# A change to a kernel

A Trainium2 kernel in raw Bass. Each change is traced through the code before it is run; then its result is given, and at the end why.

## The inputs

From the reference program:

~~~python
D_MODEL = 1024
BATCH = 1
SEQ = 256
DEPTH = 1
CTX_LEN = 256
GRID_W = 64
GDN_HEADS = 8
GDN_DK = 64
GDN_DV = 64
SSD_HEADS = 8
SSD_HEADDIM = 64
SSD_GROUPS = 2
SSD_STATE = 128
CONV_W = 5
CHUNK = 64
N_EXPERTS = 32
TOP_K = 4
D_EXPERT = 1024
SWIGLU_LIMIT = 7.0
SWIGLU_ALPHA = 1.702
MOE_BLOCK = 256
EPS = 1e-6
GDN_QK = GDN_HEADS * GDN_DK
GDN_V = GDN_HEADS * GDN_DV
GDN_CONV_CH = 2 * GDN_QK + GDN_V
GDN_COLS = GDN_CONV_CH + GDN_V + 4 * GDN_HEADS
SSD_INNER = SSD_HEADS * SSD_HEADDIM
SSD_BC = SSD_GROUPS * SSD_STATE
SSD_CONV_CH = SSD_INNER + 2 * SSD_BC
SSD_COLS = SSD_CONV_CH + SSD_INNER + 2 * SSD_HEADS
IN_COLS = GDN_COLS + SSD_COLS
D_MIX = GDN_V + SSD_INNER
kernel_name = "hybrid_gdn_ssd_moe_diffusion_layer"
~~~

The reference program's inputs, by name, type and shape:

~~~text
x: float32 [1, 256, 1024]
c: float32 [1, 1024]
ctx: float32 [1, 256, 1024]
c_ctx: float32 [1024]
w_ada: float32 [1, 1024, 6144]
b_ada: float32 [1, 6144]
norm_pre_mix: float32 [1, 1024]
norm_post_mix: float32 [1, 1024]
norm_pre_ffn: float32 [1, 1024]
norm_post_ffn: float32 [1, 1024]
w_in: float32 [1, 1024, 3632]
gdn_conv_w: float32 [1, 5, 1536]
gdn_A_log: float32 [1, 2, 8]
gdn_dt_bias: float32 [1, 2, 8]
gdn_norm_w: float32 [1, 64]
ssd_conv_w: float32 [1, 5, 1024]
ssd_conv_b: float32 [1, 1024]
ssd_A_log: float32 [1, 2, 8]
ssd_dt_bias: float32 [1, 2, 8]
ssd_D: float32 [1, 8]
ssd_norm_w: float32 [1, 512]
w_out: float32 [1, 1024, 1024]
w_router: float32 [1, 1024, 32]
b_router: float32 [1, 32]
w_gate: float32 [1, 32, 1024, 1024]
b_gate: float32 [1, 32, 1024]
w_up: float32 [1, 32, 1024, 1024]
b_up: float32 [1, 32, 1024]
w_down: float32 [1, 32, 1024, 1024]
b_down: float32 [1, 32, 1024]
~~~

## The kernel

This version passes the check below. Parts that the changes do not touch are left out, as marked.

~~~python
from contextlib import ExitStack
import concourse.bass as bass
from concourse import mybir
F32 = mybir.dt.float32
BF16 = mybir.dt.bfloat16
I32 = mybir.dt.int32
ALU = mybir.AluOpType
ACT = mybir.ActivationFunctionType
AX = mybir.AxisListType
P = 128
D = 1024
KT = D // P
CTX = SEQ = 256
ROWS, GRID_W = 4, 64
H = 8
C = 64
NT = 4
# ... lines 18 to 26 left out
LEVELS = (2, 4, 8, 16, 32)
# ... lines 28 to 34 left out
FM = ([("k", i, True) for i in range(4)] + [("q", i, False) for i in range(4)]
      + [("v", i, True) for i in range(4)] + [("xs", i, True) for i in range(4)]
      + [("b", i, True) for i in range(2)] + [("c", i, False) for i in range(2)])
NFM = len(FM)
NKQ = 8
TURNED = []
for _i in range(NKQ, NFM):
    if FM[_i][0] in ("v", "xs", "b"):
        TURNED.append(_i)
    if NKQ + 2 <= _i < NKQ + 6:
# ... lines 45 to 50 stand in the diff
    for name, n in (("ident", 128), ("pick", 2), ("eps", 1), ("lnq", 1), ("zero", 1),
                    ("tri", 256), ("neg", 256), ("same", 128), ("row", 256),
                    ("qmask", 5 * 256), ("rowb", 128),
                    ("before", 128), ("ones", 128), ("slots", 128), ("iota32", 32),
                    ("eye96", 32)):
        CONSTS[name] = (at, n)
# ... lines 57 to 59 left out
NFIRST = CONSTS["tri"][0]
# ... lines 61 to 65 left out
class Lane:
# ... lines 67 to 72 left out
    def mark(self, *step):
        self.n += 1
        if step:
            key = (self.name,) + step
            assert self.book.new.get(key, (self.sem_name,))[0] == self.sem_name, step
            self.book.new[key] = (self.sem_name, self.n)
        return self.sem, 1
    def own(self):
        return self.sem, self.n if self.turn is None else self.turn * self.per + self.n
    def at(self, who, *step, back=0, turn=None):
        name, value = self.book.old.get((who,) + step) or self.book.new.get((who,) + step) or (f"{who}_dry", 1)
        assert self.book.dry or (who,) + step in self.book.old, (who, step)
        if name in self.book.per_old:
            value = ((self.turn if turn is None else turn) - back) * self.book.per_old[name] + value
        return self.sems(name), value
# ... lines 88 to 94 left out
def view(ap, *dims):
    names = "abcdef"[:len(dims)]
    if len(dims) == 1:
        return ap
    return ap.rearrange(f"p ({' '.join(names)}) -> p {' '.join(names)}",
                        **{n: d for n, d in zip(names[:-1], dims[:-1])})
def lay_out_sbuf():
    at = {}
    def put(base, *items):
        for name, n in items:
            assert name not in at
            at[name] = (base, n)
            base += n
        assert base <= ARENA, (base, items)
        return base
# ... lines 110 to 113 left out
    g = put(ops, ("ada", 2 * 4096), ("modp", 4 * 512), ("modq", 512), ("nrm", 6 * 512), ("wsm", 384))
    late = ops + 14336
    assert g <= late
    put(late, ("xmT", KT * 768), ("win", 3 * 1024), ("pad", 2 * 520), ("conv", 2 * 512), ("xh", D), ("sc", 256))
    g = put(ops, ("MT", 2 * 2048), ("attnT", 2048), ("DT", 4 * 512))
    assert g == at["modp"][0]
    g = put(g, ("X0", 1024), ("XT0", 1024), ("Q", 1024), ("XTf", 2048), ("Xn", 512), ("Tn", 512))
    assert g == late
    put(g, ("kdS", 4096), ("US", 4096), ("WT", 2048), ("keG", 4 * 512))
    free = CONSTS["qmask"][0]
# ... lines 124 to 130 stand in the diff
    at["ahead1"] = (at["h"][0], 4096)
    e = put(e, ("ahead0", 4096), ("ring", PIECES * 4096))
    assert at["ahead2"][0] + 4096 == at["h"][0] and at["ahead1"][0] + 4096 == at["route"][0]
    put(at["ring"][0] + 3 * 4096, ("wout", KT * D), ("yt", 4 * 512), ("mixT", KT * 256))
    assert at["wout"][0] >= at["O"][0] + 1024 and at["yt"][0] >= at["kdS"][0] + 8192
    e = put(CONSTS["tri"][0], ("bst", D), ("b_part01", D), ("wr", 256))
    assert e <= CONSTS["before"][0]
    put(CONSTS["tri"][0], ("hid", 4 * 512))
    put(CONSTS["tri"][0], ("passed", BLOCKS * 32))
# ... lines 140 to 144 left out
AT = lay_out_sbuf()
def layer_program(nc, book, x, ctx, consts, cc, b_ada, w_ada, wfm, wz, wsm, cols, small, wrow, w_out, w_router,
                  w_gate, w_up, w_down, b_gate, b_up, b_down, out):
    stack = ExitStack()
    with stack:
        arena = stack.enter_context(nc.sbuf_tensor("arena", [P, ARENA], F32))
        intab = stack.enter_context(nc.sbuf_tensor("intab", [1, 112], I32))
        ps = [stack.enter_context(nc.psum_tensor(f"bank{i}", [P, 512], F32))[:, :] for i in range(8)]
# ... lines 153 to 157 left out
        def area(name, lo=0, n=None):
            base, size = AT[name]
            n = size - lo if n is None else n
            assert lo + n <= size, name
            return arena[:, base + lo:base + lo + n]
        def const(name, lo=0, n=None):
            base, size = CONSTS[name]
            return area("const", base + lo, size - lo if n is None else n)
        ident = const("ident")
# ... lines 167 to 169 left out
        eye64, eye32, group = area("eye64"), area("eye32"), area("group")
        qmask = view(const("qmask"), 5, 2, 128)
# ... lines 172 to 178 left out
        dskip, gnw = area("small", 64, 8), area("small", 72, 64)
# ... lines 180 to 186 left out
        zs = view(area("z"), 4, 512)
# ... lines 188 to 239 left out
        MT = view(area("MT"), 2, 32, C)
        X0, XT0, Q = (view(area(n), 2, 16, 32) for n in ("X0", "XT0", "Q"))
        XTf = view(area("XTf"), 32, C)
        Xn, Tn = (view(area(n), 16, 32) for n in ("Xn", "Tn"))
        keG = view(area("keG"), 4, H, C)
        WT = [view(area("WT", 1024 * t, 1024) if t < 2 else area("kT", 1024 * (t - 2), 1024), 4, 2, 128) for t in range(NT)]
        attnT = view(area("attnT"), 2, 2, H, C)
        Z8, Y8 = (view(area(n), 4, 8, 8) for n in ("Z8", "Y8"))
# ... lines 248 to 253 stand in the diff
        tric = view(area("tric"), 2, C)
        steps = ([view(area("attnT", 512 * G, 512), H, C) for G in range(4)] + [view(area("Q", 512 * G, 512), H, C) for G in range(2)]
# ... lines 256 to 262 stand in the diff
        SSt = view(area("Q"), 2, 512)
        mix = view(area("mix"), 2, D)
# ... lines 265 to 269 left out
        dskip_eye = area("XT0", 512, 512)
# ... lines 271 to 345 left out
        def _(sp):
# ... lines 347 to 390 left out
            for i in range(3, NFM):
# ... lines 392 to 396 left out
                    load_ada(use)
            L.stage("proj")
# ... lines 399 to 405 stand in the diff
            load("wout0", wout[:, 0:4], w_out_v[:, 0:4])
            for m, b in enumerate((b_gate, b_up, b_down)):
# ... lines 408 to 414 left out
            def piece(n, first, expert):
                m, c = order[n]
                place = (PIECES * first + n) % PLACES
                src = halves[m][bass.ds(expert, 1), c].rearrange("e p n -> p (e n)")
                sp.dma_start(places[place], src).then_inc(sems(f"in_place{place}"), 16)
# ... lines 420 to 472 left out
        def _(pe):
# ... lines 474 to 510 left out
            def z_of(m, t, half):
# ... lines 512 to 516 left out
                base = 256 + 256 * m + 128 * t
# ... lines 518 to 522 left out
            def small_products():
# ... lines 524 to 527 left out
                for part in range(2):
                    for k in range(KT):
                        g = k % 4
                        dst = view(ps[2 + part][32 * g:32 * g + 32, :], 2, 256)
# ... lines 532 to 580 left out
            def fm(i):
# ... lines 582 to 587 left out
                for k in range(KT):
# ... lines 589 to 592 left out
                    dst = ps[i % 2][:, 0:512 if both else 256]
                    if both:
                        dst = view(dst, 2, 256)
# ... lines 596 to 599 left out
            def norms():
                for i in range(NKQ):
# ... lines 602 to 605 left out
                    bk = ps[(2, 6, 4, 5)[i % 4]]
                    mm(bk[:, 0:w], const("same"), norm_of(i), start=True, stop=True).then_inc(*L.mark("ssq", i))
            def turn(i):
# ... lines 609 to 612 left out
                src = kT[:, j] if kind == "k" else bT[:, j] if kind == "b" else conv[:, i % 2]
# ... lines 614 to 624 left out
            def gram(t):
                if t == 3:
                    pe.wait_ge(*L.at("dve", "rel", 5))
                first = gram_bank[t]
# ... lines 629 to 678 left out
            L.stage("delta")
            def unit(b, u):
                return b[:, 128 * u:128 * u + 128]
# ... lines 682 to 702 stand in the diff
                pe.wait_ge(*L.at("dve", "Q", b))
                for u in range(16):
                    for d in range(2):
                        for hh in range(2):
                            r = quarter(2 * hh + d)
                            last = mm(ps[4 + b][r, 32 * u:32 * u + 32], XT0[r, d, u, :], Q[r, d, u, :], start=True, stop=True)
                last.then_inc(*L.mark("XQ", b))
                if b == 0:
                    pe.wait_ge(*L.at("dve", "MT", 5))
                for d in range(2):
                    for u in range(16):
                        for i in range(4):
                            r = quarter(i)
                            last = mm(ps[6 + d][r, 32 * u:32 * u + 32], Q[r, d, u, :], XT0[r, d, u, :], start=True, stop=True)
                last.then_inc(*L.mark("QX", b))
            def last_product(b):
                pe.wait_ge(*L.at("act", "Xn", b))
                for u in range(16):
                    for d in range(2):
                        other = slice(32 - 32 * d, 64 - 32 * d)
                        for hh in range(2):
                            from_, to = quarter(2 * hh + d), quarter(2 * hh + 1 - d)
                            last = mm(ps[4 + b][to, 32 * u:32 * u + 32], MT[from_, b, 16 * d + u, other], Xn[from_, u, :],
                                      start=True, stop=True)
                last.then_inc(*L.mark("T", b))
# ... lines 728 to 735 stand in the diff
                        for hh in range(2):
                            from_, to = quarter(2 * hh + 1 - d), quarter(2 * hh + d)
# ... lines 738 to 752 stand in the diff
                            for par in range(2):
                                for half in range(2):
                                    r = slice(64 * half, 64 * half + 64)
                                    last = mm(ps[half][64 * par:64 * par + 64, 256 * d + 64 * hp:256 * d + 64 * hp + 64],
                                              keG[r, 2 * (t % 2) + d, 2 * hp + par, :], XTf[r, 16 * d + 8 * (t % 2) + 2 * hp + par, :],
# ... lines 758 to 765 stand in the diff
                                last = mm(ps[2 + d][r, 64 * head:64 * head + 64], XTf[r, 16 * d + 8 * (t % 2) + head, :],
                                          v_tm[r, t, 64 * head:64 * head + 64], start=True, stop=True)
# ... lines 768 to 777 stand in the diff
                    for half in range(2):
                        r = slice(64 * half, 64 * half + 64)
                        last = mm(bk[r, 64 * head:64 * head + 64], gA[r, 2 + t, ch:ch + 1].broadcast_to([64, 64]),
# ... lines 781 to 786 stand in the diff
                            r = slice(64 * half, 64 * half + 64)
                            tokens = slice(128 * t + 64 * half, 128 * t + 64 * half + 64)
                            last = mm(ps[7][r, 64 * (2 * t + g):64 * (2 * t + g) + 64],
                                      bT[:, g, 256 + 128 * t + 64 * half:320 + 128 * t + 64 * half], cT[:, g, tokens], start=True, stop=True)
                last.then_inc(*L.mark("cb"))
            def ssd_input(n, d):
                t, half = divmod(step_of(n, d), 2)
# ... lines 794 to 801 left out
            pe.wait_ge(*L.at("act", "pad", NFM - 1))
# ... lines 803 to 805 left out
            level_p(0)
# ... lines 807 to 809 left out
            gram(3)
            pe.wait_ge(*L.at("dve", "rel", 7))
# ... lines 812 to 827 stand in the diff
            pe.wait_ge(*L.at("dve", "srel", 1))
            for n in range(8):
                if n:
                    pe.wait_ge(*L.at("dve", "S", n))
                    for head in range(H):
                        hp, par = divmod(head, 2)
                        r = slice(64 * par, 64 * par + 64)
                        for d in range(2):
                            t, half = divmod(step_of(n, d), 2)
# ... lines 837 to 852 left out
                pe.wait_ge(*L.at("pool", "kdS", 1 if n < 4 else 3))
# ... lines 854 to 1085 left out
        def _(act):
            L = lane("act")
            f = nc.scalar.activation
            def xt_out(t, ks, step):
# ... lines 1090 to 1092 left out
                base = {2: 256, 3: 384, 0: 0, 1: 128}[t]
                for k in ks:
                    src = ps[xt_bank[t][k // 4]][:, (k % 4) * 128:(k % 4) * 128 + 128]
# ... lines 1096 to 1153 left out
            def silu_of(i):
# ... lines 1155 to 1157 left out
                dst = {"k": kT, "q": qT, "b": bT, "c": cT}[kind][:, j] if kind in "kqbc" else conv[:, i % 2, 0:w]
                f(dst, conv[:, i % 2, 0:w], ACT.Silu).then_inc(*L.mark("silu", i))
            def turned_of(i):
# ... lines 1161 to 1163 left out
                dst = {"k": k_tm, "v": v_tm, "xs": xs_tm, "b": b_tm}[kind][:, :, 128 * j:128 * j + 128]
                f(dst, view(ps[4 + n % 2][:, :], 4, 128), ACT.Copy).then_inc(*L.mark("turned", i))
            for i in range(NFM + 1):
                if i < NFM:
# ... lines 1168 to 1171 left out
                    f(pad[:, i % 2, 0:w, 2:258], view(ps[i % 2][:, 0:256 * w], w, 256) if both
                      else ps[i % 2][:, 0:256].rearrange("p (a b) -> p a b", a=1), ACT.Copy).then_inc(*L.mark("pad", i))
                    if i <= NKQ + 1:
                        silu_of(i)
                if i == NKQ + 1:
                    for m in range(NKQ):
                        act.wait_ge(*L.at("pe", "ssq", m))
                        bk = ps[(2, 6, 4, 5)[m % 4]]
                        f(norm_of(m), bk[:, 0:512 if FM[m][2] else 256], ACT.Ln, bias=const("eps")).then_inc(*L.mark("ln", m))
# ... lines 1181 to 1193 left out
                if ADA_AT <= i < ADA_AT + 8:
# ... lines 1195 to 1198 left out
                    f(modq, ps[3][:, :], ACT.Copy).then_inc(*L.mark("mod", use))
                if NKQ + 1 < i < NFM:
# ... lines 1201 to 1205 left out
            act.nop().then_inc(*L.mark("end", "proj"))
            barrier(act, L, "proj")
# ... lines 1208 to 1228 stand in the diff
                    for half in range(2):
                        f(WT[t][:, :, :, 64 * half:64 * half + 64].rearrange("p h d c -> p d h c"), view(ps[half][:, :], 2, 4, C),
                          ACT.Copy, scale=-1.0).then_inc(*L.mark("WT", t))
                    if b == 0:
                        for d in range(2):
                            act.wait_ge(*L.at("pe", "U", 2 * t + d))
                            for half in range(2):
                                r = slice(64 * half, 64 * half + 64)
                                f(US[r, step_of(2 * t + half, d)], ps[2 + d][r, :], ACT.Copy).then_inc(*L.mark("U", 2 * t + d))
            def ssd_decay(G):
                act.wait_ge(*L.at("dve", "srel", G))
                f(sM[:, G], sM[:, G], ACT.Exp).then_inc(*L.mark("sDT", G))
            def ssd_steps(G):
                t, d = divmod(G, 2)
                act.wait_ge(*L.at("dve", "smt", G))
                for head in range(H):
                    f(sM[:, G, head], sM[:, G, head], ACT.Copy,
                      scale=sp_[:, 2 + t, 16 + 8 * d + head:17 + 8 * d + head]).then_inc(*L.mark("sM", G))
            def ssd_weigh(t, d):
                act.wait_ge(*L.at("pool", "wss"))
                act.wait_ge(*L.at("pe", "W", 3))
                for head in range(H):
                    f(xw[1][:, t - 2, d, head, :], xs_tm[:, t, 64 * head:64 * head + 64], ACT.Copy,
                      scale=wss[:, t, 8 * d + head:8 * d + head + 1]).then_inc(*L.mark("xw", t, d))
# ... lines 1253 to 1261 stand in the diff
            ssd_weigh(2, 0)
            for d in range(2):
                act.wait_ge(*L.at("pe", "BX", 0, d))
                f(SSt[:, d], ps[2 + d][:, :], ACT.Copy).then_inc(*L.mark("SS", 1, d))
            ssd_decay(2)
            ssd_weigh(3, 1)
            ssd_decay(3)
# ... lines 1269 to 1274 left out
            for t in range(2):
                act.wait_ge(*L.at("dve", "Oss", t))
                f(ssq[:, 8 * t:8 * t + 8], ngrp[:, t, 0:8], ACT.Sqrt, scale=1.0 / C, bias=const("eps")).then_inc(*L.mark("Or", t))
            act.wait_ge(*L.own())
            L.stage("ssd")
            def mixed_out(m, t):
                act.wait_ge(*L.at("pe", "mixT", m, t))
                src = view(ps[1][:, :], 4, 128)
                if m == 0:
                    f(mixT[:, 0:4, 128 * t:128 * t + 128], src, ACT.Copy).then_inc(*L.mark("mixT", m, t))
                else:
                    for k in range(4):
                        dst = mixT[:, 4 + k, :].rearrange("p (r w) -> p w r", r=ROWS)[:, 32 * t:32 * t + 32, :]
                        f(dst, src[:, k].rearrange("p (w r) -> p w r", r=ROWS), ACT.Copy).then_inc(*L.mark("mixT", m, t))
            def y_root(t):
                act.wait_ge(*L.at("dve", "Yss", t))
                f(newt[:, t, 13:15], ngrp[:, t, 0:2], ACT.Sqrt, scale=1.0 / 256, bias=const("eps")).then_inc(*L.mark("Yr", t))
            mixed_out(0, 0)
            act.wait_ge(*L.at("pe", "rcols"))
            f(rcols, view(ps[4][:, 0:32], 2, KT, 2)[:, :, :, 0], ACT.Copy).then_inc(*L.mark("rcols"))
# ... lines 1295 to 1383 left out
        def _(dve):
# ... lines 1385 to 1448 left out
            def xt_out(t, ks, step):
                dve.wait_ge(*L.at("pe", "xT", t))
                j, base = (0, 128 * t) if t >= 2 else (1, 128 * t)
                for k in ks:
                    src = ps[xt_bank[t][k // 4]][:, (k % 4) * 128:(k % 4) * 128 + 128]
                    v.tensor_scalar(xmT[:, k, base:base + 128], src, a1[:, k, j:j + 1], modc[:, k, j:j + 1], ALU.mult, ALU.add).then_inc(*L.mark(step, t))
            def modulation(half):
# ... lines 1456 to 1458 left out
                dst = modc.rearrange("p (s k) j -> p s k j", s=2)[:, :, four]
                src = view(ps[2 + half][:, 0:32], 2, 8, 2)[:, :, four]
# ... lines 1461 to 1510 left out
            def conv_of(i):
# ... lines 1512 to 1517 left out
                dst = conv[:, i % 2, 0:n].rearrange("p (a b) -> p a b", a=w)
                for tap in range(5):
                    src = pad[:, i % 2, 0:w, tap:tap + 256]
# ... lines 1521 to 1546 left out
            def couple(G):
# ... lines 1548 to 1551 left out
                for par in range(2):
                    bk, DT_ = ps[gram_bank[t] + par], DTs[G][:, par:8:2]
                    if t >= 2:
                        v.tensor_tensor(attnT[:, t - 2, d, par:8:2], view(bk[:, 256:512], 4, C), DT_, ALU.mult).then_inc(*L.mark())
                    u = 16 * d + 8 * t_in
                    src = bk[:, 256:512] if t == 1 else bk[:, 0:256]
                    v.tensor_tensor(MT[:, b, u + par:u + 8:2], view(src, 4, C), DT_, ALU.mult).then_inc(*L.mark("MT", G))
            def pack_blocks(b):
                dve.wait_ge(*L.own())
                packed = view(area("tmp", 512, 512), 32, 16)
# ... lines 1562 to 1568 stand in the diff
                dve.wait_ge(*L.own())
                v.transpose(view(area("tmp", 0, 512), 16, 32), packed.rearrange("p u c -> p c u")).then_inc(*L.mark())
            def solve_rows(b):
# ... lines 1572 to 1586 left out
                for i in range(2, 8):
                    t_ = view(area("tmp", 0, 4 * i * i), 4, i, i)
                    dve.wait_ge(*L.own())
                    v.tensor_tensor(t_, Y8[:, :, 0:i, 0:i].rearrange("p b j k -> p b k j"),
                                    Z8[:, :, i, 0:i].unsqueeze(2).broadcast_to([P, 4, i, i]), ALU.mult).then_inc(*L.mark())
                    dve.wait_ge(*L.own())
                    v.tensor_reduce(Y8[:, :, i, 0:i], t_, AX.X, ALU.add).then_inc(*L.mark())
            def solve_corner(b):
                t_ = view(area("tmp"), 2, 8, 8, 8)
                dve.wait_ge(*L.own())
                for j in range(2):
                    v.tensor_tensor(t_[:, j], Y8[:, 2 * j].rearrange("p j k -> p k j").unsqueeze(2).broadcast_to([P, 8, 8, 8]),
                                    Z21[:, j].unsqueeze(1).broadcast_to([P, 8, 8, 8]), ALU.mult).then_inc(*L.mark())
                dve.wait_ge(*L.own())
                v.tensor_reduce(T1.rearrange("p a b c -> p (a b c)"), view(area("tmp"), 128, 8), AX.X, ALU.add).then_inc(*L.mark())
                dve.wait_ge(*L.own())
                for j in range(2):
                    v.tensor_tensor(t_[:, j], Y8[:, 2 * j + 1].unsqueeze(2).broadcast_to([P, 8, 8, 8]),
                                    T1[:, j].unsqueeze(1).broadcast_to([P, 8, 8, 8]), ALU.mult).then_inc(*L.mark())
            def solve_whole(b):
                t_ = view(area("tmp"), 2, 8, 8, 8)
                dve.wait_ge(*L.own())
                for j in range(2):
# ... lines 1610 to 1612 left out
                    v.tensor_reduce(Ysym[:, j, 8:16, 0:8], t_[:, j], AX.X, ALU.add).then_inc(*L.mark())
                dve.wait_ge(*L.own())
                for j in range(2):
                    v.tensor_copy(Ysym[:, j, 0:8, 8:16], Ysym[:, j, 8:16, 0:8].rearrange("p r k -> p k r")).then_inc(*L.mark("Ysym", b))
            def spread_inverses(b):
                src = view(area("tmp", 0, 512), 32, 16)
# ... lines 1619 to 1627 stand in the diff
                        v.tensor_tensor(dst[:, d].rearrange("p u (b c) -> p u b c", b=2),
                                        src[:, 16 * d:16 * d + 16, :].unsqueeze(2).broadcast_to([P, 16, 2, 16]),
                                        m_.rearrange("p (b c) -> p b c", b=2).unsqueeze(1).broadcast_to([P, 16, 2, 16]),
                                        ALU.mult).then_inc(*L.mark(step, b))
# ... lines 1632 to 1643 stand in the diff
                if ADA_AT < i <= ADA_AT + 8:
                    row_out(i - ADA_AT + 3)
                if i == 2:
                    dve.wait_ge(*L.at("pe", "cum"))
                    for d in range(2):
                        for t in range(NT):
# ... lines 1650 to 1654 left out
                    dve.wait_ge(*L.at("act", "lnb"))
                    v.tensor_tensor(Gs, Gc[:, :, 0:16], lnb, ALU.add).then_inc(*L.mark("Gs"))
                if i == NKQ + 2:
# ... lines 1658 to 1664 stand in the diff
                if i == SOLVE_AT + 1:
                    decay(2)
                    decay(3)
# ... lines 1668 to 1684 left out
            def quarter(i):
                return slice(32 * i, 32 * i + 32)
            for G in range(4, 8):
                decay(G)
            level(0)
            for G in range(4, 8):
                couple(G)
            pack_blocks(1)
            solve_rows(1)
# ... lines 1694 to 1705 stand in the diff
                cb = view(ps[7][:, 128 * (G // 2):128 * (G // 2) + 128], 2, C).unsqueeze(2).broadcast_to([P, 2, 4, C])
                s_ = sM[:, G].rearrange("p (g h) c -> p g h c", g=2)
                v.tensor_tensor(s_, s_, cb, ALU.mult).then_inc(*L.mark("smt", G))
            def ssd_state(n, d):
                dve.wait_ge(*L.at("pe", "BX", n, d))
# ... lines 1711 to 1720 stand in the diff
                ssd_couple(G)
            for n in range(4):
                t, d = divmod(n, 2)
                dve.wait_ge(*L.at("pe", "U", 4 + n))
                for half in range(2):
                    r = slice(64 * half, 64 * half + 64)
                    v.tensor_copy(US[r, step_of(4 + 2 * t + half, d)], ps[2 + n % 2][r, :]).then_inc(*L.mark("U", 4 + n))
            for n in range(8):
                if n:
                    dve.wait_ge(*L.at("pe", "WS", n))
                    if n < 4:
                        dve.wait_ge(*L.at("act", "U", 3))
# ... lines 1733 to 1747 left out
                        v.tensor_copy(nxt[:, 256 * d:256 * d + 256], ps[4 + d][:, 0:256]).then_inc(*L.mark("S", 1))
# ... lines 1749 to 1752 left out
                        v.tensor_tensor(nxt[:, c_], Se[:, n % 2, c_], ps[4 + d][:, 0:256], ALU.add).then_inc(*L.mark("S", n + 1))
# ... lines 1754 to 1762 left out
            def read_out(t):
# ... lines 1764 to 1766 left out
                for d in range(2):
                    for par in range(2):
                        e_ = eG[:, 2 + t, 8 * d + par:8 * d + 8:2].unsqueeze(2).broadcast_to([P, 4, C])
                        dst = (o_ if d == 0 else tmp).rearrange("p (a b c) -> p a b c", a=4, b=2)[:, :, par, :]
# ... lines 1771 to 1939 left out
            v.tensor_copy(intab[0:1, 111:112], extra[0:1, 0:1]).then_inc(*L.mark("first"))
# ... lines 1941 to 2050 left out
        def _(pool):
            L = lane("pool")
            g_ = nc.gpsimd
            L.stage("proj")
            for half, step in enumerate(("xmTA", "xmT")):
                pool.wait_ge(*L.at("act", step, 2))
                pool.wait_ge(*L.at("dve", step, 3))
                for r in range(ROWS):
                    four = slice(4 * half, 4 * half + 4)
                    dst = xmT[:, four, 512:768].rearrange("p k (w r) -> p k w r", r=ROWS)[:, :, :, r]
# ... lines 2061 to 2068 left out
                g_.tensor_copy(eye64[r], ident[r, 64 * half:64 * half + 64]).then_inc(*L.mark("eye64"))
# ... lines 2070 to 2072 left out
            g_.tensor_tensor(eye32, eye64[:, 0:32], eye64[:, 32:64], ALU.add).then_inc(*L.mark("eye32"))
# ... lines 2074 to 2087 left out
            g_.tensor_scalar(own[:, 2], own[:, 2], 1.5, None, ALU.mult).then_inc(*L.mark())
            for d in range(2):
                pool.wait_ge(*L.own())
                g_.tensor_tensor(mX[:, d], own[:, 1 - d], mQ[:, d], ALU.add).then_inc(*L.mark())
                pool.wait_ge(*L.own())
                g_.tensor_tensor(mX[:, d], mX[:, d], own[:, 2], ALU.subtract).then_inc(*L.mark("masks"))
            for i in range(NKQ):
                kind, j, both = FM[i]
                src = {"k": kT, "q": qT}[kind][:, j]
                pool.wait_ge(*L.at("act", "silu", i))
                pool.wait_ge(*L.own())
                g_.tensor_tensor(norm_of(i), src, src, ALU.mult).then_inc(*L.mark("sq", i))
            def start_decay(G):
# ... lines 2101 to 2103 left out
                g_.tensor_tensor(DTs[G], reach[:, d].unsqueeze(1).broadcast_to([P, H, C]),
                                 Gs[:, t, 8 * d:8 * d + 8].unsqueeze(2).broadcast_to([P, H, C]), ALU.subtract).then_inc(*L.mark("NG", G))
            def steps_of(G):
                t, d = divmod(G, 2)
                pool.wait_ge(*L.own())
                g_.tensor_tensor(steps[G], tric[:, d].unsqueeze(1).broadcast_to([P, H, C]),
                                 gA[:, t, 8 * d:8 * d + 8].unsqueeze(2).broadcast_to([P, H, C]), ALU.mult).then_inc(*L.mark("steps", G))
# ... lines 2111 to 2115 left out
            for i in range(NKQ):
                kind, j, both = FM[i]
                dst = {"k": kT, "q": qT}[kind][:, j]
                pool.wait_ge(*L.at("act", "rn", i))
                pool.wait_ge(*L.own())
                g_.tensor_tensor(dst, dst, norm_of(i), ALU.mult).then_inc(*L.mark("kT", i))
            pool.wait_ge(*L.at("dve", "row", 11))
            pool.wait_ge(*L.own())
# ... lines 2124 to 2129 stand in the diff
            pool.wait_ge(*L.at("dve", "eglb"))
            for par in range(2):
                r = slice(64 * par, 64 * par + 64)
                for c_ in range(8):
                    for d in range(2):
                        pool.wait_ge(*L.own())
                        g_.tensor_copy(eglS[r, step_of(c_, d), d], eglb[r, c_ % 2, c_ // 2, 8 * d + par:8 * d + 8:2]).then_inc(*L.mark("eglS"))
# ... lines 2137 to 2144 left out
            def keg(G):
                t, d = divmod(G, 2)
                if G >= 4:
                    pool.wait_ge(*L.at("pe", "W", G // 2 - 2))
# ... lines 2149 to 2162 stand in the diff
                    g_.tensor_tensor(view(kdS[:, 2 * t + d], H, C), view(k_tm[:, t], H, C),
                                     ekdb[:, t, 8 * d:8 * d + 8].unsqueeze(2).broadcast_to([P, H, C]), ALU.mult).then_inc(*L.mark("kdS", t))
# ... lines 2165 to 2177 stand in the diff
                pool.wait_ge(*L.own())
                g_.tensor_tensor(sM[:, G], negc[:, d].unsqueeze(1).broadcast_to([P, H, C]),
# ... lines 2180 to 2194 stand in the diff
                g_.tensor_tensor(view(dskip_eye, H, C)[r], ident[r, 64 * half:64 * half + 64].unsqueeze(1).broadcast_to([64, H, C]),
                                 dskip[r].unsqueeze(2).broadcast_to([64, H, C]), ALU.mult).then_inc(*L.mark())
            def skip(t):
                pool.wait_ge(*L.at("act", "sM", 2 * t))
                pool.wait_ge(*L.own())
                s_ = sM[:, 2 * t].rearrange("p h c -> p (h c)")
                g_.tensor_tensor(s_, s_, dskip_eye, ALU.add).then_inc(*L.mark("skip", t))
            def ssd_fade(n, d):
# ... lines 2203 to 2206 left out
                g_.tensor_tensor(view(state_of(n + 1)[:, d], H, C), view(state_of(n)[:, d], H, C), e_, ALU.mult).then_inc(*L.mark("SSe", n, d))
            fades = {1: ((1, 0), (1, 1)), 2: ((2, 0),), 3: ((2, 1),), 4: ((3, 0),), 5: ((3, 1), (4, 0)),
                     6: ((4, 1), (5, 0), (5, 1), (6, 0), (6, 1))}
            for n in range(1, 7):
# ... lines 2211 to 2214 left out
                g_.tensor_tensor(view(Se[:, n % 2], 8, C), view(cur, 8, C), e_, ALU.mult).then_inc(*L.mark("Se", n))
# ... lines 2216 to 2224 left out
            g_.tensor_tensor(wrs, wr, rcols[:, 0].unsqueeze(2).broadcast_to([P, KT, 32]), ALU.mult).then_inc(*L.mark("wrs"))
# ... lines 2226 to 2228 left out
            g_.tensor_tensor(b_all, b_all, b_rt, ALU.add).then_inc(*L.mark("b_all"))
# ... lines 2230 to 2277 left out
def constants(np):
# ... lines 2279 to 2287 left out
    def level(n, d, c, s):
        if d:
            c, s = s, c
        block = (c // (2 * n) == s // (2 * n)) & (c % (2 * n) >= n) & (s % (2 * n) < n)
        return (c == s) * 1.0 - block
# ... lines 2293 to 2307 left out
~~~

## The check

Each version is built for the chip and then run in the instruction-level simulator with its race detector on. The run must end, and the outputs must be finite and agree with the reference within bounds. A version can fail by a data race, a semaphore race, a deadlock, NaN or inf, wrong values, a read of memory that it has not written, or a refusal by the build. The simulator fills memory that was never written with NaN and refuses most reads of bytes that still belong to an earlier tile.

## Change 1, to the kernel above

~~~diff
--- before.py
+++ after.py
@@ -45,6 +45,7 @@
         TURNED.append(_i - NKQ - 2)
 ADA_AT = 1
 SOLVE_AT = 11
+GROUP_ORDER = (0, 2, 1, 3)
 CONSTS = {}
 def _const_layout():
     at = 0
@@ -124,7 +125,12 @@
     free = put(free, ("Z21", 128), ("T1", 128), ("own", 96), ("mX", 64), ("mQ", 64), ("tric", 128), ("eye64", 64), ("eye32", 32), ("group", 4))
     assert free <= CONSTS["qmask"][0] + 256 * LEVELS.index(16)
     put(CONSTS["qmask"][0] + 256 * LEVELS.index(32), ("negc", 128), ("negs", 128))
+    put(CONSTS["qmask"][0] + 256 * LEVELS.index(16), ("blocks", 128), ("edge", 32), ("off", 4))
     put(at["x"][0], ("tmp", 1024), ("Ysym", 512), ("Z8", 256), ("Y8", 256))
+    put(at["X0"][0], ("inv_t", 2048))
+    put(at["US"][0] + 2048, ("inv", 2048))
+    put(at["kdS"][0] + 2048, ("down", 2048))
+    assert at["XT0"][0] == at["X0"][0] + 1024
     put(at["Xn"][0], ("O", 1024))
     e = put(keep, ("mix", 2 * D), ("h", 2 * D), ("hT", KT * 256), ("route", 1500), ("bias", 3 * 512), ("hp", 3 * D))
     at["ahead2"] = (at["rows"][0] + 2 * D, 4096)
@@ -248,6 +254,8 @@
         Z21, T1 = (view(area(n), 2, 8, 8) for n in ("Z21", "T1"))
         Ysym = view(area("Ysym"), 2, 16, 16)
         mX, mQ = (view(area(n), 2, 32) for n in ("mX", "mQ"))
+        blocks, edge, off = view(area("blocks"), 2, 4, 16), view(area("edge"), 2, 16), area("off")
+        inv_t, inv, down = (view(area(n), 32, C) for n in ("inv_t", "inv", "down"))
         kdS, US = view(area("kdS"), 8, 512), view(area("US"), 8, 512)
         S, Sx, Se = view(area("MT", 0, 2048), 4, 512), area("XT0", 0, 512), view(area("X0"), 2, 512)
         sM = DT
@@ -256,7 +264,6 @@
                  + [view(area(n), H, C) for n in ("Xn", "Tn")])
         g_bank = (6, 7, 6, 7, 0, 1, 4, 5)
         gram_bank = (2, 2, 6, 0)
-        p_bank = (2, 6)
         DTs = [DT[:, G] for G in range(4)] + [view(area("XTf", 512 * G, 512), H, C) for G in range(4)]
         xw = [view(area("MT", 2048, 2048), 2, 2, H, C), view(area("keG"), 2, 2, H, C)]
         SS = [view(area(n, lo, 1024), 2, 512) for n, lo in (("XTf", 0), ("XTf", 1024), ("k_tm", 0), ("k_tm", 1024))]
@@ -399,7 +406,7 @@
             sp.wait_ge(*L.own())
             sp.nop().then_inc(*L.mark("end", "proj"))
             barrier(sp, L, "proj")
-            sp.wait_ge(*L.at("dve", "XT0", 1))
+            sp.wait_ge(*L.at("dve", "inv", GROUP_ORDER[3]))
             load("x", xin, x.rearrange("(t p) d -> p t d", p=P))
             w_out_v = w_out.rearrange("(k p) n -> p k n", p=P)
             sp.wait_ge(*L.at("pe", "KV", 6))
@@ -682,21 +689,17 @@
             def quarter(i):
                 return slice(32 * i, 32 * i + 32)
             def level_p(b):
-                if b == 0:
-                    pe.wait_ge(*L.at("dve", "MT", 3))
-                    pe.wait_ge(*L.at("pool", "eye32"))
-                    for d in range(2):
-                        mm(ps[2 + d], ident, eye32.unsqueeze(1).broadcast_to([P, 16, 32]), start=True, stop=False)
-                else:
-                    pe.wait_ge(*L.at("pool", "unit", 7))
-                    pe.wait_ge(*L.at("act", "XTd", 0))
+                pe.wait_ge(*L.at("dve", "MT", 3))
+                pe.wait_ge(*L.at("pool", "eye32"))
+                for d in range(2):
+                    mm(ps[2 + d], ident, eye32.unsqueeze(1).broadcast_to([P, 16, 32]), start=True, stop=False)
                 pe.wait_ge(*L.at("dve", "X0", b))
                 for d in range(2):
                     for u in range(16):
                         for i in range(4):
                             r = quarter(i)
-                            last = mm(ps[p_bank[b] + d][r, 32 * u:32 * u + 32], MT[r, b, 16 * d + u, 32 * (i % 2):32 * (i % 2) + 32],
-                                      X0[r, d, u, :], start=b == 1, stop=b == 1 or u == 15)
+                            last = mm(ps[2 + d][r, 32 * u:32 * u + 32], MT[r, b, 16 * d + u, 32 * (i % 2):32 * (i % 2) + 32],
+                                      X0[r, d, u, :], start=False, stop=u == 15)
                 last.then_inc(*L.mark("P", b))
             def level_x(b):
                 pe.wait_ge(*L.at("dve", "XT0", b))
@@ -728,8 +731,6 @@
             def last_level(b):
                 pe.wait_ge(*L.at("act", "Tn", b))
                 pe.wait_ge(*L.at("act", "XTd", b))
-                if b:
-                    pe.wait_ge(*L.at("dve", "XTd", b))
                 for u in range(16):
                     for d in range(2):
                         other = slice(32 - 32 * d, 64 - 32 * d)
@@ -738,15 +739,31 @@
                             last = mm(ps[4 + b][to, 32 * u:32 * u + 32], Tn[from_, u, :], XTf[from_, 16 * d + u, other],
                                       start=True, stop=True)
                 last.then_inc(*L.mark("XTo", b))
+            def downward(n, g):
+                if n == 0:
+                    pe.wait_ge(*L.at("dve", "inv_t", g))
+                    pe.wait_ge(*(L.at("act", "WT", 1) if g < 2 else L.at("act", "U", 3)))
+                elif n == 1:
+                    pe.wait_ge(*L.at("dve", "inv", g))
+                    pe.wait_ge(*L.at("dve", "down", g))
+                else:
+                    pe.wait_ge(*L.at("dve", "whole", n - 1, g))
+                for u in range(8 * g, 8 * g + 8):
+                    for half in range(2):
+                        r = slice(64 * half, 64 * half + 64)
+                        last = mm(ps[g][r, 64 * (u % 8):64 * (u % 8) + 64], (down[r, u, :] if n else MT[r, 1, u, :]),
+                                  (inv_t, inv, XTf, XTf)[n][r, u, :], start=True, stop=True)
+                last.then_inc(*L.mark("down", n, g))
             def solved(b):
-                pe.wait_ge(*L.at("act", "XTo", b))
-                if b:
-                    pe.wait_ge(*L.at("dve", "XTo", 1))
-                else:
+                if b == 0:
+                    pe.wait_ge(*L.at("act", "XTo", b))
                     pe.wait_ge(*L.at("dve", "MT", 7))
                 for t in range(2 * b, 2 * b + 2):
                     pe.wait_ge(*L.at("pool", "keG", 2 * t + 1))
-                    if t:
+                    if b:
+                        for g in (0, 1) if t == 2 else (2, 3):
+                            pe.wait_ge(*L.at("dve", "whole", 3, GROUP_ORDER[g]))
+                    if t in (1, 3):
                         pe.wait_ge(*L.at("act", "WT", t - 1))
                     for d in range(2):
                         for hp in range(4):
@@ -758,8 +775,8 @@
                                               start=True, stop=True)
                     last.then_inc(*L.mark("W", t))
                     for d in range(2):
-                        if t:
-                            pe.wait_ge(*L.at("act" if t <= 2 else "dve", "U", 2 * t - 2 + d))
+                        if t in (1, 3):
+                            pe.wait_ge(*L.at("act" if t == 1 else "dve", "U", 2 * t - 2 + d))
                         for head in range(H):
                             for half in range(2):
                                 r = slice(64 * half, 64 * half + 64)
@@ -768,10 +785,8 @@
                         last.then_inc(*L.mark("U", 2 * t + d))
             def ssd_decay(G):
                 t, d = divmod(G, 2)
-                bk = ps[(6, 4, 6, 6)[G]]
-                if G == 1:
-                    pe.wait_ge(*L.at("act", "XTo", 0))
-                elif G:
+                bk = ps[(6, 5, 6, 6)[G]]
+                if G > 1:
                     pe.wait_ge(*L.at("dve", "srel", (0, 2)[G - 2]))
                 for head in range(H):
                     ch = 16 + 8 * d + head
@@ -781,6 +796,7 @@
                                   tri[r, d, 64 * half:64 * half + 64], start=True, stop=True)
                 last.then_inc(*L.mark("sG", G))
             def ssd_gram():
+                pe.wait_ge(*L.at("act", "silu", NFM - 1))
                 for t in range(2):
                     for g in range(2):
                         for half in range(2):
@@ -812,16 +828,13 @@
             level_x(0)
             last_product(0)
             last_level(0)
+            ssd_gram()
+            ssd_decay(0)
             solved(0)
-            level_p(1)
-            level_x(1)
-            last_product(1)
-            last_level(1)
-            pe.wait_ge(*L.at("act", "XTd", 1))
-            pe.wait_ge(*L.at("dve", "XTd", 1))
-            ssd_decay(0)
+            for n in range(4):
+                for g in GROUP_ORDER:
+                    downward(n, g)
             ssd_decay(1)
-            ssd_gram()
             solved(1)
             pe.wait_ge(*L.at("act", "WT", 3))
             pe.wait_ge(*L.at("dve", "U", 7))
@@ -1208,21 +1221,21 @@
             L.stage("delta")
             def quarter(i):
                 return slice(32 * i, 32 * i + 32)
-            def inverses(b):
-                act.wait_ge(*L.at("pe", "XQ", b))
-                f(Xn, view(ps[4 + b][:, :], 16, 32), ACT.Copy).then_inc(*L.mark("Xn", b))
-                act.wait_ge(*L.at("pe", "QX", b))
+            def inverses():
+                act.wait_ge(*L.at("pe", "XQ", 0))
+                f(Xn, view(ps[4][:, :], 16, 32), ACT.Copy).then_inc(*L.mark("Xn", 0))
+                act.wait_ge(*L.at("pe", "QX", 0))
                 act.wait_ge(*L.at("pool", "XTf"))
-                for d in range(1 if b else 2):
+                for d in range(2):
                     for i in range(4):
                         r = quarter(i)
-                        f(XTf[r, 16 * d:16 * d + 16, 32 * (i % 2):32 * (i % 2) + 32], view(ps[6 + d][r, :], 16, 32), ACT.Copy).then_inc(*L.mark("XTd", b))
-                act.wait_ge(*L.at("pe", "T", b))
-                f(Tn, view(ps[4 + b][:, :], 16, 32), ACT.Copy, scale=-1.0).then_inc(*L.mark("Tn", b))
-                act.wait_ge(*L.at("pe", "XTo", b))
-                for hh, d in ((0, 0), (0, 1), (1, 0), (1, 1)) if b == 0 else ((0, 0), (0, 1)):
+                        f(XTf[r, 16 * d:16 * d + 16, 32 * (i % 2):32 * (i % 2) + 32], view(ps[6 + d][r, :], 16, 32), ACT.Copy).then_inc(*L.mark("XTd", 0))
+                act.wait_ge(*L.at("pe", "T", 0))
+                f(Tn, view(ps[4][:, :], 16, 32), ACT.Copy, scale=-1.0).then_inc(*L.mark("Tn", 0))
+                act.wait_ge(*L.at("pe", "XTo", 0))
+                for hh, d in ((0, 0), (0, 1), (1, 0), (1, 1)):
                     r = quarter(2 * hh + d)
-                    f(XTf[r, 16 * d:16 * d + 16, 32 - 32 * d:64 - 32 * d], view(ps[4 + b][r, :], 16, 32), ACT.Copy).then_inc(*L.mark("XTo", b))
+                    f(XTf[r, 16 * d:16 * d + 16, 32 - 32 * d:64 - 32 * d], view(ps[4][r, :], 16, 32), ACT.Copy).then_inc(*L.mark("XTo", 0))
             def solutions(b):
                 for t in range(2 * b, 2 * b + 2):
                     act.wait_ge(*L.at("pe", "W", t))
@@ -1253,9 +1266,8 @@
             f(ssq[:, 0:1], const("eps"), ACT.Exp).then_inc(*L.mark())
             for G in range(4, 8):
                 decays(G)
-            inverses(0)
+            inverses()
             solutions(0)
-            inverses(1)
             ssd_decay(0)
             ssd_decay(1)
             solutions(1)
@@ -1562,7 +1574,7 @@
                 for g in range(4):
                     src, of = MT[:, b, :, 16 * g:16 * g + 16], group[:, g:g + 1]
                     if g == 0:
-                        v.tensor_scalar(packed, src, of, None, ALU.mult).then_inc(*L.mark())
+                        v.tensor_scalar(packed, src, of, None, ALU.mult).then_inc(*L.mark("first", b))
                     else:
                         dve.wait_ge(*L.own())
                         v.scalar_tensor_tensor(out=packed, in0=src, scalar=of, in1=packed, op0=ALU.mult, op1=ALU.add).then_inc(*L.mark("packed", b))
@@ -1619,9 +1631,17 @@
                 dve.wait_ge(*L.own())
                 v.transpose(src.rearrange("p u c -> p c u"), area("Ysym").rearrange("p (u c) -> p c u", c=16)).then_inc(*L.mark("turned", b))
                 dve.wait_ge(*L.at("pool", "masks"))
+                dve.wait_ge(*L.own())
                 if b:
-                    dve.wait_ge(*L.at("pe", "QX", b - 1))
-                dve.wait_ge(*L.own())
+                    dve.wait_ge(*L.at("pe", "QX", 0))
+                    dve.wait_ge(*L.at("pool", "blocks"))
+                    for dst, step in ((inv_t, "inv_t"), (inv, "inv")):
+                        for g in GROUP_ORDER:
+                            m_ = blocks[:, g // 2 if step == "inv_t" else 1 - g // 2]
+                            v.tensor_tensor(dst[:, 8 * g:8 * g + 8].rearrange("p u (b c) -> p u b c", b=4),
+                                            src[:, 8 * g:8 * g + 8, :].unsqueeze(2).broadcast_to([P, 8, 4, 16]),
+                                            m_.unsqueeze(1).broadcast_to([P, 8, 4, 16]), ALU.mult).then_inc(*L.mark(step, g))
+                    return
                 for dst, step in ((X0, "X0"), (XT0, "XT0")):
                     for d in range(2):
                         m_ = mX[:, d if step == "X0" else 1 - d]
@@ -1632,12 +1652,15 @@
             def level(b):
                 dve.wait_ge(*L.at("pe", "P", b))
                 for d in range(2):
-                    v.tensor_tensor(Q[:, d], view(ps[p_bank[b] + d][:, :], 16, 32), mQ[:, d].unsqueeze(1).broadcast_to([P, 16, 32]), ALU.mult).then_inc(*L.mark("Q", b))
-            def inverses(b):
-                dve.wait_ge(*L.at("pe", "QX", b))
-                for i in range(4):
-                    r = quarter(i)
-                    v.tensor_copy(XTf[r, 16:32, 32 * (i % 2):32 * (i % 2) + 32], view(ps[7][r, :], 16, 32)).then_inc(*L.mark("XTd", b))
+                    v.tensor_tensor(Q[:, d], view(ps[2 + d][:, :], 16, 32), mQ[:, d].unsqueeze(1).broadcast_to([P, 16, 32]), ALU.mult).then_inc(*L.mark("Q", b))
+            def downward(n, g):
+                us = slice(8 * g, 8 * g + 8)
+                dve.wait_ge(*L.at("pe", "down", n, g))
+                if n == 0:
+                    v.tensor_tensor(down[:, us].rearrange("p u (b c) -> p u b c", b=4), view(ps[g][:, :], 8, 4, 16),
+                                    off.unsqueeze(1).unsqueeze(3).broadcast_to([P, 8, 4, 16]), ALU.mult).then_inc(*L.mark("down", g))
+                else:
+                    v.tensor_tensor(XTf[:, us], view(ps[g][:, :], 8, C), inv[:, us], ALU.add).then_inc(*L.mark("whole", n, g))
             for i in range(NFM + 1):
                 if i < NFM:
                     conv_of(i)
@@ -1658,7 +1681,7 @@
                     dve.wait_ge(*L.at("pe", "eglb"))
                     v.tensor_copy(eglb.rearrange("p a b c -> p (a b c)"), ps[6][:, 256:512]).then_inc(*L.mark("eglb"))
                     dve.wait_ge(*L.at("pool", "eye64"))
-                    v.tensor_reduce(group, eye64.rearrange("p (g c) -> p g c", g=4), AX.X, ALU.add).then_inc(*L.mark())
+                    v.tensor_reduce(group, eye64.rearrange("p (g c) -> p g c", g=4), AX.X, ALU.add).then_inc(*L.mark("group"))
                 if i == SOLVE_AT:
                     decay(0)
                     decay(1)
@@ -1694,12 +1717,14 @@
             solve_corner(1)
             solve_whole(1)
             spread_inverses(1)
-            level(1)
-            inverses(1)
+            dve.wait_ge(*L.own())
+            for n in range(4):
+                for g in GROUP_ORDER:
+                    downward(n, g)
             def ssd_rel(G):
                 dve.wait_ge(*L.at("pe", "sG", G))
                 dve.wait_ge(*L.at("pool", "sNG", G))
-                v.tensor_tensor(sM[:, G], view(ps[(6, 4, 6, 6)[G]][:, :], H, C), sM[:, G], ALU.add).then_inc(*L.mark("srel", G))
+                v.tensor_tensor(sM[:, G], view(ps[(6, 5, 6, 6)[G]][:, :], H, C), sM[:, G], ALU.add).then_inc(*L.mark("srel", G))
             def ssd_couple(G):
                 dve.wait_ge(*L.at("act", "sDT", G))
                 dve.wait_ge(*L.at("pe", "cb"))
@@ -1711,10 +1736,6 @@
                 dve.wait_ge(*L.at("pool", "SSe", n, d))
                 dst = state_of(n + 1)[:, d]
                 v.tensor_tensor(dst, dst, ps[2 + d][:, :], ALU.add).then_inc(*L.mark("SS", n + 1, d))
-            dve.wait_ge(*L.at("pe", "XTo", 1))
-            for hh, d in ((1, 0), (1, 1)):
-                r = quarter(2 * hh + d)
-                v.tensor_copy(XTf[r, 16 * d:16 * d + 16, 32 - 32 * d:64 - 32 * d], view(ps[5][r, :], 16, 32)).then_inc(*L.mark("XTo", 1))
             for G in range(2):
                 ssd_rel(G)
             for G in range(2):
@@ -2124,6 +2145,13 @@
             g_.memset(area("Y8"), 0.0).then_inc(*L.mark())
             pool.wait_ge(*L.own())
             g_.memset(view(area("Y8"), 4, 64)[:, :, 0:64:9], 1.0).then_inc(*L.mark("Y8"))
+            pool.wait_ge(*L.at("dve", "group"))
+            g_.tensor_tensor(edge, mX[:, :, 0:16], mX[:, :, 16:32], ALU.add).then_inc(*L.mark())
+            g_.tensor_scalar(off, group, -1.0, None, ALU.add).then_inc(*L.mark())
+            for d in range(2):
+                pool.wait_ge(*L.own())
+                g_.tensor_tensor(blocks[:, d], edge[:, d].unsqueeze(1).broadcast_to([P, 4, 16]),
+                                 group.unsqueeze(2).broadcast_to([P, 4, 16]), ALU.mult).then_inc(*L.mark("blocks"))
             pool.wait_ge(*L.at("act", "ekd"))
             pool.wait_ge(*L.own())
             g_.tensor_tensor(ekdb, ekd[:, :, 0:16], beta, ALU.mult).then_inc(*L.mark())
@@ -2149,14 +2177,6 @@
                 pool.wait_ge(*L.own())
                 g_.tensor_tensor(keG[:, G % 4], view(k_tm[:, t], H, C),
                                  eG[:, t, 8 * d:8 * d + 8].unsqueeze(2).broadcast_to([P, H, C]), ALU.mult).then_inc(*L.mark("keG", G))
-            def unit_diagonal(G):
-                t, d = divmod(G, 2)
-                u = MT[:, t // 2, 16 * d + 8 * (t % 2):16 * d + 8 * (t % 2) + 8]
-                pool.wait_ge(*L.at("dve", "packed", G // 4))
-                for half in range(2):
-                    pool.wait_ge(*L.own())
-                    g_.affine_select(out=u, in_=u, compare_op=ALU.not_equal, fill=1.0, base=-64 * half,
-                                     pattern=[[0, H], [-1, C]], channel_multiplier=1).then_inc(*L.mark("unit", G))
             def last_decays(t):
                 for d in range(2):
                     pool.wait_ge(*L.own())
@@ -2165,13 +2185,14 @@
             for G in range(4):
                 keg(G)
             pool.wait_ge(*L.at("dve", "MT", 7))
+            pool.wait_ge(*L.at("dve", "first", 1))
             pool.wait_ge(*L.own())
             g_.memset(area("XTf"), 0.0).then_inc(*L.mark("XTf"))
-            pool.wait_ge(*L.at("dve", "XT0", 1))
+            pool.wait_ge(*L.at("dve", "inv", GROUP_ORDER[3]))
+            for t in range(2):
+                last_decays(t)
             for G in range(4, 8):
-                unit_diagonal(G)
-            for t in range(NT):
-                last_decays(t)
+                keg(G)
             for G in range(4):
                 t, d = divmod(G, 2)
                 pool.wait_ge(*L.at("dve", "MT", 4 + G))
@@ -2180,15 +2201,16 @@
                                  Gc[:, 2 + t, 16 + 8 * d:24 + 8 * d].unsqueeze(2).broadcast_to([P, H, C]), ALU.subtract).then_inc(*L.mark("sNG", G))
             pool.wait_ge(*L.own())
             g_.tensor_tensor(wss, ekd[:, :, 16:32], sp_[:, :, 16:32], ALU.mult).then_inc(*L.mark("wss"))
-            for t in range(2):
-                g_.tensor_tensor(view(zs[:, t], H, C), view(zs[:, t], H, C), gnw.unsqueeze(1).broadcast_to([P, H, C]), ALU.mult).then_inc(*L.mark("zg", t))
-            for G in range(4, 8):
-                keg(G)
-            pool.wait_ge(*L.at("pe", "T", 1))
+            pool.wait_ge(*L.at("pe", "down", 0, GROUP_ORDER[3]))
             for t, d in ((0, 0), (1, 1), (1, 0), (0, 1)):
                 pool.wait_ge(*L.own())
                 g_.tensor_tensor(xw[0][:, t, d], view(xs_tm[:, t], H, C),
                                  wss[:, t, 8 * d:8 * d + 8].unsqueeze(2).broadcast_to([P, H, C]), ALU.mult).then_inc(*L.mark("xw", t, d))
+            pool.wait_ge(*L.at("pe", "down", 3, GROUP_ORDER[3]))
+            for t in range(2, NT):
+                last_decays(t)
+            for t in range(2):
+                g_.tensor_tensor(view(zs[:, t], H, C), view(zs[:, t], H, C), gnw.unsqueeze(1).broadcast_to([P, H, C]), ALU.mult).then_inc(*L.mark("zg", t))
             for half in range(2):
                 r = slice(64 * half, 64 * half + 64)
                 pool.wait_ge(*L.own())
~~~

### Trace

1. Hunks in diff order.
 - `GROUP_ORDER = (0, 2, 1, 3)` is new.
 - New areas: `blocks`, `edge`, `off` at qmask level 16; `inv_t` over X0 and XT0; `inv` over US+2048; `down` over kdS+2048. Views for them are added and `p_bank` is dropped.
 - SP's x load waits on dve `inv` 3.
 - PE `level_p` is for b=0 only, in banks 2 and 3. `downward(n, g)` writes bank g. `solved` has new waits. `ssd_decay(1)` moves to bank 5. `ssd_gram` and `ssd_decay(0)` move before `solved(0)`.
 - ACT `inverses` is for b=0 only.
 - DVE gains marks `first` and `group`, a b=1 branch in `spread_inverses`, and `downward`.
 - Pool builds `blocks`, drops `unit_diagonal`, and reorders `last_decays`, `keg`, `xw` and `zg`.

2. Space at qmask. `blocks` 128 + `edge` 32 + `off` 4 = 164 words from offset 768, ending at 932. `negc` starts at 1024, and the assertion on `free` keeps the earlier names below 768. Pool writes `edge` after an own wait that covers `mX`. Whether another engine still reads level 16 of qmask at that point stands in left-out lines, so it is set aside.

3. Is the algebra right? n=0 gives MTᵀ·inv_t. `off` = group − 1, so own blocks become 0 and the others −1. n=1 gives downᵀ·inv + inv = D − D·N·D, with D = inv and N the off-diagonal blocks of MT. Each further n applies T = D − D·N·T. Four 16-blocks make D·N nilpotent of order 4, so n = 1, 2, 3 suffice. The masks for group g use direction g//2: `inv_t` takes `blocks[d]` as X0 takes `mX[d]`, and `inv` takes `blocks[1-d]` as XT0 does. The removed unit diagonal is not needed, because own blocks are masked out. The values agree.

4. Do the overlays hold?
 - `inv_t` overwrites X0/XT0 after `dve.wait_ge(*L.at("pe", "QX", 0))`, the last PE read of XT0; P read X0 earlier on the same queue.
 - `inv` holds US steps 4 to 7. ACT's copies for t=0,1 must stay in steps 0 to 3; the body of `step_of` is left out, though the `kdS` wait `1 if n < 4 else 3` agrees with it.
 - `down` holds kdS slots 4 to 7. `last_decays(2)` and `(3)` come after pe `down` 3,3.
 - `xw[0]` overwrites MT[1] after pe `down` 0,3, the last n=0 read.

5. PE entering `downward`. For g=0 and g=1, banks 0 and 1 were read by ACT's WT copies, and act `WT` 1 is waited on. For g=2 and g=3, act `U` 3 covers banks 2 and 3. n=1 waits on dve `down` g, n=2 on `whole` 1,g, and n=3 on `whole` 2,g. Each rewrite of a bank therefore follows DVE's read of that same bank. XTf is first rewritten after pe `down` 1,g, and matmuls complete in program order, so the reads of `solved(0)` are finished.

6. Banks of the moved SSD work. Bank 7 (`ssd_gram`) and bank 6 (`ssd_decay(0)`) held QX, drained by ACT's XTd, and `last_level(0)` waits for act `XTd` 0. Bank 5 was last read for dve `rel` 7, which PE has waited on. `ssd_decay(1)` has no wait and needs none for its bank.

7. Leaving `downward`: who has read banks 0 to 3 when `solved(1)` writes them? The last round issues down(3,0), down(3,2), down(3,1), down(3,3) into banks 0, 2, 1, 3. DVE reads them in that order in `whole` 3,g. For t=2 PE waits on pool `keG` 5, then `for g in (0, 1) if t == 2` with `GROUP_ORDER[g]`, which is groups 0 and 2. Since `if t in (1, 3)` is false, there is no WT wait. Those groups are the right XTf data: units 0–7 and 16–23.

8. The destination is `ps[half]`. With half=0 it is bank 0, whose reader `whole` 3,0 is waited on. With half=1 it is bank 1, whose reader is `whole` 3,1, the third in DVE's order. PE waits only up to the second, `whole` 3,2. The first W matmul with half=1 writes ps[1][0:64, 0:64]. DVE's `v.tensor_tensor(XTf[:, us], view(ps[g][:, :], 8, C), ...)` for g=1 reads all of bank 1, those bytes included.

9. Does another path order them? Pool's `keG` 5 follows dve `inv` 3 and pe `W` 0, both before any `whole`. `ssd_decay(1)` waits for nothing. PE's own order places down(3,1) before W, but says nothing of DVE's read. The U part of t=2 has the same gap: `ps[2 + d]` with d=1 is bank 3, read by `whole` 3,3, and `if t in (1, 3)` again skips the wait. Only t=3 waits on groups 1 and 3, after both banks were rewritten. The printed lines of `solved` run on without a gap that could hide a wait.

10. The consequence by the Trainium skill's PSUM page: a TensorE write and a VectorE read of one bank and quadrant at once is a collision, and a semaphore guard per bank is required. Here, once `whole` 3,2 finishes, DVE's `whole` 3,1 and PE's W(2) are both free to run.

11. Deadlock. ACT's `solutions(0)` precedes DVE's needs for WT 1 and U 3. ACT's `ssd_decay(0)` and `(1)` need dve `srel`, which needs pe `sG` 1, issued before `solved(1)`. Pool's XTf memset waits on dve `first` 1, which DVE reaches with P 0 and gram results behind it. No cycle appears.

12. Weighing. The overlays, algebra and earlier bank handoffs close. The open place is the bank handoff from the last `downward` round to `solved(1)` at t=2: bank 1, then bank 3. It is unordered on every schedule, so the race detector should report it before any value is compared. The forecast is a data race between PE's W write for t=2 and DVE's `whole` 3,1 read.

Verdict before the run: it fails with a data race (chance of passing: 4 in 100).

### Result

The version failed with a data race.

~~~text
PsumBankConflict: PSUM bank conflict (core 0): PE WRITE(bank1) and the earlier DVE READ(bank1) both use PSUM bank 1, partitions 0-31, and nothing orders them: the earlier instruction is DVE instruction #330 and engine PE is only synchronized with DVE instructions through #329.
Prior Instruction I-5305 : DVE TensorTensor wait:S[pe_delta]>=34 out=[dt.float32@arena_set+37769:[[53093, 128], [1, 512]]] in=[dt.float32@bank1_set:[[512, 128], [1, 512]], dt.float32@arena_set+46985:[[53093, 128], [1, 512]]] op=AluOpType.add  update:S[dve_delta]++1
Current Instruction I-2067 :  PE Matmult out=[dt.float32@bank1_set:[[512, 64], [1, 64]]] in=[dt.float32@arena_set+3435209:[[53093, 64], [1, 64]], dt.float32@arena_set+3448521:[[53093, 64], [1, 64]]] start_tensor_calc=True stop_tensor_calc=True tile_size=(64, 64) tile_position=(64, 0) 
~~~

## Trying a fix

Steps 7 to 9 hold: DVE #330 is `whole` 3,1, and #329 is `whole` 3,2, PE's last wait. The t=2 U product has the same gap on bank 3. Before t=2 writes anything, PE must wait for `GROUP_ORDER[3]`, covering all four banks.

~~~diff
--- before.py
+++ after.py
@@ -762,6 +762,5 @@
                     pe.wait_ge(*L.at("pool", "keG", 2 * t + 1))
                     if b:
-                        for g in (0, 1) if t == 2 else (2, 3):
-                            pe.wait_ge(*L.at("dve", "whole", 3, GROUP_ORDER[g]))
+                        pe.wait_ge(*L.at("dve", "whole", 3, GROUP_ORDER[3]))
                     if t in (1, 3):
                         pe.wait_ge(*L.at("act", "WT", t - 1))
~~~

DVE marks `whole` 3 in the order 0, 2, 1, 3, so the wait on group 3 covers the reads of banks 0 to 3 before W and U at t=2. It adds no cycle: DVE's last `downward` needs only products that PE issued earlier. No space or count of marks changes. The remaining risk is a later fault that the first race hid, most likely in the reordered Pool work or the SSD part. Chance of passing: 84 in 100.

The patched version passed the check.

The pass confirms that waiting on `whole` 3,3 closes bank 1's race and, by DVE's order, the U gap on bank 3, which no run showed alone; the patched version was not run on a chip. "Before t=2 writes anything" is too strong: W needs only up to `whole` 3,1, and U with d=1 needs `whole` 3,3. The patch cures the fault but over-orders: it holds W for `whole` 3,3 as well. By the code, a wait on `whole` 3,1 before W and one on `whole` 3,3 before U with d=1 would be enough; that form was not run.

## Why change 1 failed

The rule is the Trainium skill's PSUM page's: two engines on one bank and quadrant need an order, so a wait for the data read does not by itself free the bank written. Before the change, ACT was the last reader of banks 0 to 3, and the t=2 waits on act `WT` 1 and `U` 2 and 3 protected W and U.

A chip is exposed too: by that page, a TensorE write and a VectorE read on one bank and quadrant at once raise `PSUM_COLLISION` and can return wrong data. W is released just as DVE's next read may start. Not run on a chip.

The trace in hindsight. The forecast was right, and step 8 decided it.

Step 11's "DVE's needs for WT 1 and U 3" is loose. In `downward` those waits are PE's, at n=0, and DVE meets them through pe `down`; DVE's own `dve.wait_ge(*L.at("act", "U", 3))` comes later, under `if n < 4`. What else DVE waits for before `first` 1 stands in `decay` and the first lines of `couple`, which are left out. The conclusion of no cycle still holds, and the patched version, with those waits unchanged, ran to its end.

Step 2's doubt about qmask level 16 and step 4's about `step_of` rested on left-out lines. The patched version leaves both overlays alone and passed, which supports them in the simulator.

To carry over. When a product writes PSUM banks that another engine has used, map every wait twice: once to the data the product reads, and once to the other engines' last access to each bank and quadrant it writes. Where groups run out of numeric order, the two can end at different marks.
